# A change to a kernel

A Trainium2 kernel in raw Bass. Each change is traced through the code before it is run; then its result is given, and at the end why.

## The inputs

From the reference program:

~~~python
D_MODEL = 1024
BATCH = 1
SEQ = 1024
DEPTH = 1
DEC_BATCH = 8
DEC_SEQ = 1
PAST_LEN = 2048
PAGE_SIZE = 128
HEAD_DIM = 64
GLA_HEADS = 4
GLA_LOWRANK = 16
GLA_TAU = 16.0
GLA_CHUNK = 64
NSA_HEADS = 8
NSA_KV_HEADS = 2
NSA_GROUP = NSA_HEADS // NSA_KV_HEADS
CMP_BLOCK = 32
CMP_STRIDE = 16
CMP_HIDDEN = 64
SEL_BLOCK = 64
SEL_RATIO = SEL_BLOCK // CMP_STRIDE
SEL_TOPK = 16
WINDOW = 512
NSA_QBLOCK = 128
FORCE_SCORE = 1.0e4
MLSTM_HEADS = 4
MLSTM_CHUNK = 64
CONV_WIDTH = 4
D_FF = 4 * D_MODEL
EPS = 1e-6
GLA_W = GLA_HEADS * HEAD_DIM
NSA_W = NSA_HEADS * HEAD_DIM
KV_W = NSA_KV_HEADS * HEAD_DIM
MLSTM_W = MLSTM_HEADS * HEAD_DIM
MIX_W = GLA_W + NSA_W + MLSTM_W
IN_SPLITS = (GLA_W, GLA_W, GLA_W, GLA_W, GLA_LOWRANK,
             NSA_W, KV_W, KV_W, KV_W, KV_W, KV_W, KV_W, 3 * NSA_HEADS,
             MLSTM_W, MLSTM_W, MLSTM_HEADS, MLSTM_HEADS, MLSTM_W)
IN_W = sum(IN_SPLITS)
kernel_name = 'hybrid_gla_nsa_mlstm_step'
~~~

The reference program's inputs, by name, type and shape:

~~~text
x_prompt: float32 [1, 1024, 1024]
x_sample: float32 [8, 1, 1024]
cache_nsa_kv: float32 [1, 160, 128, 4, 2, 64]
cache_nsa_win: float32 [1, 8, 512, 2, 2, 64]
state_gla: float32 [1, 8, 4, 64, 64]
state_mlstm_c: float32 [1, 8, 4, 64, 64]
state_mlstm_n: float32 [1, 8, 4, 64]
state_mlstm_m: float32 [1, 8, 4]
state_mlstm_conv: float32 [1, 8, 3, 256]
page_table: int32 [8, 16]
norm1_g: float32 [1, 1024]
w_in: float32 [1, 1024, 3120]
gla_a_w: float32 [1, 16, 256]
gla_a_b: float32 [1, 256]
gla_norm_g: float32 [1, 64]
nsa_qk_g: float32 [1, 4, 64]
nsa_gate_b: float32 [1, 24]
cmp_pe: float32 [1, 2, 32, 64]
cmp_w1: float32 [1, 2, 32, 64, 64]
cmp_b1: float32 [1, 2, 64]
cmp_w2: float32 [1, 2, 64, 64]
cmp_b2: float32 [1, 2, 64]
ml_conv_w: float32 [1, 4, 256]
ml_conv_b: float32 [1, 256]
ml_wq: float32 [1, 4, 64, 64]
ml_wk: float32 [1, 4, 64, 64]
ml_gate_b: float32 [1, 2, 4]
ml_norm_g: float32 [1, 64]
ml_skip: float32 [1, 256]
w_out: float32 [1, 1024, 1024]
norm2_g: float32 [1, 1024]
w_up: float32 [1, 1024, 4096]
w_down: float32 [1, 4096, 1024]
~~~

## The kernel

This version passes the check below. Parts that the changes do not touch are left out, as marked.

~~~python
import concourse.bass as bass
from concourse import mybir
from contextlib import ExitStack
F32 = mybir.dt.float32
F32R = mybir.dt.float32r
U32 = mybir.dt.uint32
I32 = mybir.dt.int32
ACT = mybir.ActivationFunctionType
ALU = mybir.AluOpType
AX = mybir.AxisListType
ds = bass.ds
P = 128
D = 1024
T = 1024
NS = 8
TT = T + NS
NT = 3
TC = TT // NT
KD = D // P
TQ = T // P
# ... lines 21 to 42 left out
        last = nc.tensor.matmul(out, wL, mH, start=False, stop=(k == n - 1))
    return last
GQ, GK, GV, GR, GA = 0, 256, 512, 768, 1024
NQ, NG, MU, MV, MI, MF, MO = 1040, 2320, 2344, 2600, 2856, 2860, 2864
HP = 2
CH = 128
NCH = T // CH
NB = T // 16 - 1
# ... lines 51 to 57 left out
def project_and_prepare(nc, io, keep):
# ... lines 59 to 61 left out
    xTd = io["xT"].rearrange("(k p) t -> p k t", p=P)
    zT, zS = io["zT"], io["zS"]
    ident, ones, eps, hold = keep["ident"], keep["ones"], keep["eps"], keep["hold"]
    nat, gnat = keep["rows_nat"], keep["gates_nat"]
    kcmp, vcmp = keep["kcmpT"], keep["vcmp"]
    decay, vnat, mqk, mknat = keep["decay"], keep["v_nat"], keep["mqk"], keep["mk_nat"]
    R, RN, uact = keep["rows"], keep["rows_cols"], keep["uact"]
    cbias, w2, b2, g4 = keep["cbias"], keep["w2"], keep["b2"], keep["g4"]
    seq = lambda s, third: 2 * third + s if s < 2 else 3 * s + third
    whole = lambda s: seq(s, 2) + 1
    ring = lambda s: 0 if s == 0 else (s - 2) % 4
    cols = [slice(third * TC, (third + 1) * TC) for third in range(NT)]
    with ExitStack() as ctx:
# ... lines 75 to 80 left out
        zb = sb("zb", [P, 4, TT])
        zsb = sb("zsb", [NS, 512])
# ... lines 83 to 85 left out
        wc, bc, stT = sb("wc", [P, HP, 4]), sb("bc", [P, HP]), sb("stT", [P, HP, NS, 3])
# ... lines 87 to 89 left out
        hi, hid, sg = (sb(n, [64, 2, 2, 64]) for n in ("hi", "hid", "sg"))
# ... lines 91 to 97 stand in the diff
        t1, t2 = A[:, 0:TT], A[:, TT:2 * TT]
        gi, gf, t4 = (A[0:4, 3 * D + n * T:3 * D + (n + 1) * T] for n in range(3))
# ... lines 100 to 102 left out
        um = B[:, 0:HP * (3 + TT)].rearrange("p (k t) -> p k t", k=HP)
# ... lines 104 to 108 left out
        N = [ctx.enter_context(nc.psum_tensor(f"pn{i}", [P, 512], F32)) for i in range(2)]
        XT, SUM = (L[0], L[1], L[2], N[0]), N[1]
        x_in, xt_stored = ([sem(f"{n}{i}") for i in range(3)] for n in ("x_in", "xt_stored"))
        ss_ready, ssb_ready, sum_done, rms_ready, rstd_ready, g_in, const_ready, set_ready = (
            sem(n) for n in ("ss_ready", "ssb_ready", "sum_done", "rms_ready", "rstd_ready", "g_in", "const_ready", "set_ready"))
        xt_done, xt_copied, hc_ready, hH_ready, hL_ready, wH_ready, wL_ready, raw_in = (
            sem(n) for n in ("xt_done", "xt_copied", "hc_ready", "hH_ready", "hL_ready", "wH_ready", "wL_ready", "raw_in"))
        z_done, z_copied, z_stored, gates_stored = sem("z_done"), sem("z_copied"), [sem(f"z_stored{i}") for i in range(4)], sem("gates_stored")
        small_in, bd_in, w1_in, rows_in = sem("small_in"), sem("bd_in"), sem("w1_in"), sem("rows_in")
        la_done, ls_abs, ls_ln, ls_min, scanned = sem("la_done"), sem("ls_abs"), sem("ls_ln"), sem("ls_min"), sem("scanned")
        um_kept, em_ready, rows_ready, mm_kept, gates_ready = (
            sem(n) for n in ("um_kept", "em_ready", "rows_ready", "mm_kept", "gates_ready"))
        conv_done, sig_done, u_ready, mqk_done, mqk_copied = (sem(n) for n in ("conv_done", "sig_done", "u_ready", "mqk_done", "mqk_copied"))
        n_done, n_copied, zs_stored = sem("n_done"), sem("n_copied"), sem("zs_stored")
        cb_done, cb_ready, hid_done, hi_copied, hid_ready, act_sig, act_ready = (
            sem(n) for n in ("cb_done", "cb_ready", "hid_done", "hi_copied", "hid_ready", "act_sig", "act_ready"))
        kc_done, kc_copied, kss_done, krt_ready, vc_done, vc_copied = (
            sem(n) for n in ("kc_done", "kc_copied", "kss_done", "krt_ready", "vc_done", "vc_copied"))
        sq_ready, ssq_done, rt_ready, qn_ready, out_done = (
            sem(n) for n in ("sq_ready", "ssq_done", "rt_ready", "qn_ready", "out_done"))
# ... lines 129 to 131 left out
        with nc.Block() as block:
            @block.gpsimd
            def _(pool):
# ... lines 135 to 159 left out
                nc.gpsimd.tensor_copy(umtail[:, :, :], um[:, :, T:T + 3]).then_inc(um_kept, 1)
            @block.sync
            def _(sp):
                def load_weights(s):
                    sp.wait_ge(wL_ready, s)
                    sp.dma_start(raw[:, :, :], w_in[:, :, COLUMNS[s]:COLUMNS[s] + P]).then_inc(raw_in, 16)
# ... lines 166 to 172 stand in the diff
                sp.dma_start(g1[:, :], io["norm1_g"].rearrange("l (k p) -> p (l k)", p=P)).then_inc(g_in, 16)
                for t in range(3):
                    sp.dma_start(xin[:, t, :], x_p[t * P:(t + 1) * P, :]).then_inc(x_in[t], 16)
                sp.wait_ge(set_ready, 1)
                for at, n, to in GATES:
                    sp.dma_start(raw[:, :, to:to + n], w_in[:, :, at:at + n]).then_inc(raw_in, 16)
                for t in range(3, TQ + 1):
                    n, src = (P, x_p[t * P:(t + 1) * P, :]) if t < TQ else (NS, x_s[:, :])
# ... lines 181 to 192 stand in the diff
                sp.dma_start(gbias[:, :], io["ml_gate_b"].rearrange("l k h -> h (l k)")).then_inc(small_in, 16)
                sp.dma_start(st_nat, io["state_mlstm_conv"].rearrange("l s j c -> (l s j) c")).then_inc(small_in, 16)
                sp.dma_start(pe_nat, io["cmp_pe"].rearrange("l s r d -> (l s r) d")).then_inc(small_in, 16)
                for hp in range(HP):
                    sp.dma_start(wc[:, hp, :], io["ml_conv_w"][0, :, hp * P:(hp + 1) * P].rearrange("j p -> p j")).then_inc(small_in, 16)
                sp.dma_start(bc[:, :], io["ml_conv_b"].rearrange("l (k p) -> p (l k)", p=P)).then_inc(small_in, 16)
                for half in range(2):
                    sp.dma_start(g4[half * 64:half * 64 + 64, :], io["nsa_qk_g"].rearrange("l k d -> d (l k)")).then_inc(small_in, 16)
                sp.dma_start(w2[:, :, :], io["cmp_w2"].rearrange("l s e d -> e (l s) d")).then_inc(small_in, 16)
                sp.dma_start(b1[:, :], io["cmp_b1"].rearrange("l s e -> e (l s)")).then_inc(small_in, 16)
# ... lines 203 to 210 stand in the diff
                sp.wait_ge(set_ready, 2)
# ... lines 212 to 233 left out
                load_weights(7)
                sp.wait_ge(w1_in, 16 * 16)
                sp.dma_start(io["w1S"][:, :], V[:, :]).then_inc(out_done, 16)
                load_weights(8)
                sp.wait_ge(mm_kept, 1)
# ... lines 239 to 247 stand in the diff
                load_weights(14)
                store_qk(1, 10)
                load_weights(15)
                store_qk(2, 11)
                sp.wait_ge(n_copied, 23)
                sp.dma_start(io["out2"].rearrange("l b (i p) k h d -> p (l b i) (k h d)", p=P), nat[:, 0:TQ, 0:512]).then_inc(out_done, 16)
                load_weights(16)
# ... lines 255 to 260 stand in the diff
                load_weights(18)
                store_qk(5, 14)
                for s in range(19, 25):
                    load_weights(s)
# ... lines 265 to 278 left out
            def _(pe):
# ... lines 280 to 296 left out
                def product(s, third):
                    pe.wait_ge(wH_ready, s + 1)
                    pe.wait_ge(wL_ready, s + 1)
                    if s < 2:
                        pe.wait_ge(hL_ready, 3 * third + 3)
                    n = seq(s, third)
                    if n >= 3:
                        pe.wait_ge(z_copied, n - 2)
                    split_product(nc, Z[n % 3][:, 0:TC], [(winH[:, s % 2, k, :], winL[:, s % 2, k, :]) for k in range(KD)],
                                  [(hH[:, k, cols[third]], hL[:, k, cols[third]]) for k in range(KD)]).then_inc(z_done, 1)
                def decay_rows(hp):
                    if hp:
                        pe.wait_ge(ls_abs, NT)
                        pe.wait_ge(ls_min, NT)
# ... lines 311 to 323 stand in the diff
                def mlstm_rows(idx):
                    if idx == 0:
                        pe.wait_ge(u_ready, HP)
                    for third in range(NT):
                        if idx:
                            pe.wait_ge(mqk_copied, (idx - 1) * NT + third + 1)
                        nc.tensor.matmul(L[third][:, 0:TC], bd[:, idx, :], uact[:, idx % 2, cols[third]],
                                         start=True, stop=True).then_inc(mqk_done, 1)
# ... lines 332 to 339 left out
                def row_sums(n):
                    if n:
                        pe.wait_ge(rt_ready, 3 * n)
                    pe.wait_ge(sq_ready, n + 1)
                    for third in range(NT):
                        nc.tensor.matmul(L[third][:, 0:TC], blk1[:, :], qt[:, n % 2, cols[third]],
                                         start=True, stop=True).then_inc(ssq_done, 1)
# ... lines 347 to 396 left out
                last.then_inc(n_done, 1)
# ... lines 398 to 400 left out
                product(5, 1)
# ... lines 402 to 426 stand in the diff
                            rws, c = slice(slot * 64, slot * 64 + 64), slot * 32 + half * 16 + r
# ... lines 428 to 446 stand in the diff
                for h in range(2):
# ... lines 448 to 498 stand in the diff
                        product(s, third)
            @block.scalar
            def _(act):
# ... lines 502 to 508 left out
                    nc.scalar.activation(sq[0:n, :], xin[0:n, t % 3, :], ACT.Square, accum_out=ss[0:n, t % 2:t % 2 + 1]).then_inc(ss_ready, 1)
# ... lines 510 to 520 stand in the diff
                    n = P if t < TQ else NS
                    act.wait_ge(hc_ready, t + 1)
                    nc.scalar.activation(hH[:, :, t * P:t * P + n], hc[:, t % 2, :, 0:n], ACT.Copy).then_inc(hH_ready, 1)
# ... lines 524 to 526 left out
                def high_weights(s):
                    act.wait_ge(raw_in, RAW0 + 16 * s)
                    if s >= 2:
                        act.wait_ge(z_done, whole(s - 2))
                    nc.scalar.activation(winH[:, s % 2, :, :], raw[:, :, :], ACT.Copy).then_inc(wH_ready, 1)
                def store_z(s):
                    act.wait_ge(z_copied, whole(s))
                    act.dma_start(zT[COLUMNS[s]:COLUMNS[s] + P, :], zb[:, ring(s), :]).then_inc(z_stored[ring(s)], 16)
# ... lines 535 to 544 left out
# ... lines 545 to 556 stand in the diff
                        nc.scalar.activation(mqk[:, idx, cols[third]], L[third][:, 0:TC], ACT.Copy,
                                             scale=1.0 if idx < 2 else HD ** -0.5).then_inc(mqk_copied, 1)
                def hidden_out(slot):
                    act.wait_ge(hid_done, slot + 1)
                    for h in range(2):
                        last = nc.scalar.activation(hi[:, slot, h, :], L[h][64:128, slot * 64:slot * 64 + 64], ACT.Copy)
                    last.then_inc(hi_copied, 1)
                def square(n, s):
                    if n >= 2:
                        act.wait_ge(qn_ready, n - 1)
                    act.wait_ge(z_copied, whole(s))
                    nc.scalar.activation(qt[:, n % 2, :], zb[:, ring(s), :], ACT.Square).then_inc(sq_ready, 1)
# ... lines 569 to 575 left out
                for t in range(TQ + 1):
# ... lines 577 to 579 left out
                    if t:
# ... lines 581 to 587 stand in the diff
                act.wait_ge(z_copied, whole(0))
                act.dma_start(zT[MI:MI + 4, :], zb[64:68, 0, :]).then_inc(gates_stored, 16)
                act.dma_start(zT[MF:MF + 4, :], zb[96:100, 0, :]).then_inc(gates_stored, 16)
                high_weights(3)
# ... lines 592 to 613 left out
                nc.scalar.activation(gnat[0:NS, 8, :], naturals[0:NS, 192:216], ACT.Copy).then_inc(n_copied, 1)
                act.wait_ge(em_ready, 1)
                nc.scalar.activation(R[64:68, :], fc, ACT.Exp).then_inc(rows_ready, 1)
                nc.scalar.activation(R[96:100, :], mm[:, 1:1 + T], ACT.Exp, scale=-1.0).then_inc(rows_ready, 1)
# ... lines 618 to 676 stand in the diff
                high_weights(16)
                square(5, 14)
# ... lines 679 to 699 stand in the diff
            @block.vector
            def _(dve):
# ... lines 702 to 709 left out
                def gained(t):
                    n = P if t < TQ else NS
# ... lines 712 to 718 stand in the diff
                    dve.wait_ge(hH_ready, t + 1)
                    nc.vector.tensor_tensor(hL[:, :, t * P:t * P + n], hc[:, t % 2, :, 0:n], hH[:, :, t * P:t * P + n].bitcast(F32),
                                            ALU.subtract).then_inc(hL_ready, 1)
                    dve.wait_ge(rms_ready, t + 1)
                    nc.vector.reciprocal(rstd[:, t * P:t * P + n], rstd[:, t * P:t * P + n]).then_inc(rstd_ready, 1)
                def low_weights(s):
                    dve.wait_ge(wH_ready, s + 1)
                    nc.vector.tensor_tensor(winL[:, s % 2, :, :], raw[:, :, :], winH[:, s % 2, :, :].bitcast(F32), ALU.subtract).then_inc(wL_ready, 1)
                def scale_z(s, third):
                    n = seq(s, third)
                    if s < 2:
                        dve.wait_ge(rstd_ready, 3 * third + 3)
                    dve.wait_ge(z_done, n + 1)
                    dst = um[:, s - 1, 3 + third * TC:3 + (third + 1) * TC] if s in (1, 2) else zb[:, ring(s), cols[third]]
                    nc.vector.tensor_tensor(dst, Z[n % 3][:, 0:TC], rstd[:, cols[third]], ALU.mult).then_inc(z_copied, 1)
# ... lines 734 to 755 left out
                def gate_sums():
                    nc.vector.tensor_tensor_scan(fc, resets[0:4, :, :].rearrange("p i t -> p (i t)"), gf, 0.0, ALU.mult, ALU.add)
                    nc.vector.drain()
                    nc.vector.tensor_tensor(R[0:4, :], fc, mm[:, 1:1 + T], ALU.subtract).then_inc(rows_ready, 1)
                    nc.vector.tensor_tensor(R[32:36, :], gi, fc, ALU.subtract).then_inc(rows_ready, 1)
# ... lines 761 to 763 left out
# ... lines 764 to 785 stand in the diff
                def hidden_sum(slot):
                    dve.wait_ge(hi_copied, slot + 1)
                    for h in range(2):
                        last = nc.vector.tensor_tensor(hid[:, slot, h, 0:NB], L[h][0:64, slot * 64:slot * 64 + NB], hi[:, slot, h, 1:NB + 1], ALU.add)
                    last.then_inc(hid_ready, 1)
# ... lines 791 to 800 left out
                for t in range(TQ + 1):
# ... lines 802 to 805 left out
# ... lines 806 to 813 stand in the diff
# ... lines 814 to 828 left out
                low_weights(4)
                scale_z(3, 0)
# ... lines 831 to 837 stand in the diff
# ... lines 838 to 840 left out
# ... lines 841 to 903 stand in the diff
# ... lines 904 to 938 left out
FULL, WIN, CMP = 1, 2, 0
FIRST_TILE = lambda i, branch: 0 if branch == FULL else max(0, i - 4)
TILES = lambda i, branch: i + 1 if branch == FULL else min(i + 1, 5)
# ... lines 942 to 949 left out
        ring = 0
# ... lines 951 to 996 left out
                         io["zS"][s, NQ + tile * P:NQ + (tile + 1) * P].rearrange("(h d) -> h d", h=2)).then_inc(loaded, 16)
# ... lines 998 to 1001 left out
    ident, nat, gnat, kcmp, vcmp, oT = (keep[k] for k in ("ident", "rows_nat", "gates_nat", "kcmpT", "vcmp", "nsaT"))
# ... lines 1003 to 1333 left out
    ident, vnat, decay, onat = (keep[k] for k in ("ident", "v_nat", "decay", "onat"))
    q2, gbias, qbd, q64, gates, rows_of, of_rows, pages, sTa, hid = (
        at[k] for k in ("q2", "gbias", "qbd", "q64", "gates", "rows_of", "of_rows", "pages", "sTa", "hid"))
# ... lines 1337 to 1709 left out
    zT, zS = io["zT"], io["zS"]
# ... lines 1711 to 1716 left out
        rws, hp = slice((h % 2) * 64, (h % 2) * 64 + 64), h // 2
# ... lines 1718 to 1730 left out
    ident, w2, cbias, b2 = keep["ident"], keep["w2"], keep["cbias"], keep["b2"]
# ... lines 1732 to 1756 left out
        last = nc.gpsimd.tensor_copy(b2k[rws, :], b2[:, 0:1])
# ... lines 1758 to 1765 left out
def mlstm_prompt(nc, io, keep, at):
    ident, vnat, mqk, mknat, R, RN, hs = (keep[k] for k in ("ident", "v_nat", "mqk", "mk_nat", "rows", "rows_cols", "hs"))
    with ExitStack() as ctx:
# ... lines 1769 to 1780 left out
        pa, pn, pd, pc = (ctx.enter_context(nc.psum_tensor(n, [P, 512], F32)) for n in ("pam", "pnm", "pdm", "pcm"))
# ... lines 1782 to 1907 left out
    ident, eps, ones, mixS, mqd, dcd = (keep[k] for k in ("ident", "eps", "ones", "mixS", "mqk_dec", "decay_dec"))
    onat, hs, RN, uact = (keep[k] for k in ("onat", "hs", "rows_cols", "uact"))
# ... lines 1910 to 1912 left out
        at[n] for n in ("win", "qp", "own8", "pick64", "oN", "q64", "kwn", "v_new", "gates", "rows_of", "of_rows"))
# ... lines 1914 to 1917 left out
        lf, mt, wc, wl, em = (sb(n, [P, HP, NS]) for n in ("lf", "mt", "wcd", "wld", "emd"))
# ... lines 1919 to 2174 left out
    ident, eps, ones, g4, b2, mixS = (keep[k] for k in ("ident", "eps", "ones", "g4", "b2", "mixS"))
    qp, ip, own8, pick64, oN, w2d, cb, b2k = (at[n] for n in ("qp", "ip", "own8", "pick64", "oN", "w2d", "cb", "b2k"))
    q64, gates, rows_of, of_rows, ksn, v_new, sTa, hid = (
        at[k] for k in ("q64", "gates", "rows_of", "of_rows", "ksn", "v_new", "sTa", "hid"))
# ... lines 2179 to 2249 left out
                def weigh(b):
                    pe.wait_ge(pt_copied, b + 1)
                    for r in range(b * 4, b * 4 + 4):
                        for half in range(2):
                            g = half * 2 + r % 2
                            last = nc.tensor.matmul(VC1[g * 32:g * 32 + 32, :], pT[:, r, half * 32:half * 32 + 32], vall[:, half * 4:half * 4 + 4, r, :],
                                                    start=(r < 2), stop=(r >= 14))
                    if b == 3:
                        last.then_inc(av_done, 1)
# ... lines 2259 to 2473 left out
    ident, eps, ones, uact, onat, nsaT, hs, mixS, pool_flat = (
        keep[k] for k in ("ident", "eps", "ones", "uact", "onat", "nsaT", "hs", "mixS", "onat_flat"))
# ... lines 2476 to 2692 left out
                def square(third, k):
                    if k == 0:
                        if third == 2:
                            act.wait_ge(sum_done, 1)
                        dst = acc[:, third % 2, :]
                    else:
                        free = (KD - 1) * third + max(0, k - 2)
                        if free:
                            act.wait_ge(acc_done, free)
                        dst = sqt[:, k % 2, :]
                    nc.scalar.activation(dst, x2[third][:, k, :], ACT.Square).then_inc(sq_ready, 1)
# ... lines 2704 to 2932 left out
        keep = {"ident": sb("ident", [P, P]), "eps": sb("eps", [P, 1]), "ones": sb("ones", [P, P])}
        keep.update({
            "g4": sb("g4", [P, 4]), "cbias": sb("cbias", [64, 2]), "w2": sb("w2", [64, 2, HD]), "b2": sb("b2", [64, 65]),
            "uact": sb("uact", [P, HP, TT]), "rows_cols": sb("rows_cols", [P, NCH, 16]),
            "mqk_dec": sb("mqk_dec", [P, 4, NS]), "decay_dec": sb("decay_dec", [P, HP, NS]),
# ... lines 2938 to 2994 left out
~~~

## The check

Each version is built for the chip and then run in the instruction-level simulator with its race detector on. The run must end, and the outputs must be finite and agree with the reference within bounds. A version can fail by a data race, a semaphore race, a deadlock, NaN or inf, wrong values, a read of memory that it has not written, or a refusal by the build. The simulator fills memory that was never written with NaN and refuses most reads of bytes that still belong to an earlier tile. The race detector takes semaphore waits and drains, with what follows from them, as order. Queue order serves between TensorE's matmuls and transposes, except in the row-tile case below; on another engine it does not order a compute instruction's write after an earlier compute instruction's read, whatever the distance. It also counts as data races, when nothing orders them, two engines on one PSUM bank and 32-partition quadrant, reads included; two matmuls from different row tiles of one tiling mode into one bank and quadrant; and two Pool instructions in which different Q7 cores both read or both write the same 16 partitions, the cores being counted from each operand's start partition. A wait on an engine's compute instruction covers its earlier compute instructions. Most reads of SBUF or PSUM bytes last written under another tensor's name are refused, padding included.

## Change 1, to the kernel above

~~~diff
--- before.py
+++ after.py
@@ -91,7 +91,8 @@
         ksq, krt = sb("ksq", [64, 2, 64]), sb("krt", [64, 2, 64])
         A, B, C, V, E = (hold[:, at:at + n] for at, n in ((HOLD_A, 6912), (HOLD_B, 2080), (HOLD_C, 2048), (HOLD_D, 4096), (HOLD_E, 4128)))
         xin = A[:, 0:3 * D].rearrange("p (s d) -> p s d", s=3)
-        xTr = A[:, 3 * D:6 * D].rearrange("p (s k t) -> p s k t", s=3, k=KD)
+        xTr = [area[:, at:at + D].rearrange("p (k t) -> p k t", k=KD)
+               for area, at in [(V, n * D) for n in range(4)] + [(A, n * D) for n in range(3, 6)]]
         ssb = A[:, 6 * D:6 * D + 2 * P].rearrange("p (s t) -> p s t", s=2)
         sq = C[:, 0:D]
         hc = E[:, 0:2 * D].rearrange("p (s k t) -> p s k t", s=2, k=KD)
@@ -166,7 +167,7 @@
                 def store_x(t):
                     n = P if t < TQ else NS
                     sp.wait_ge(xt_copied, 2 * t + 2)
-                    sp.dma_start(xTd[:, :, t * P:t * P + n], xTr[:, t % 3, :, 0:n]).then_inc(xt_stored[t % 3], 16)
+                    sp.dma_start(xTd[:, :, t * P:t * P + n], xTr[t % 7][:, :, 0:n]).then_inc(xt_stored[min(t, 2)], 16)
                 def store_qk(n, s):
                     sp.wait_ge(qn_ready, n + 1)
                     sp.dma_start(io["qkT"][QK_ROWS[n] * P:QK_ROWS[n] * P + P, :], zb[:, ring(s), :]).then_inc(q_stored[n], 16)
@@ -181,12 +182,13 @@
                     sp.wait_ge(xt_done, t - 2)
                     sp.wait_ge(ss_ready, t - 2)
                     sp.dma_start(xin[0:n, t % 3, :], src).then_inc(x_in[t % 3], 16)
-                    store_x(t - 3)
-                    if t == 6:
+                    if t == 4:
                         load_weights(1)
-                for t in range(TQ - 2, TQ + 1):
+                    if t in (5, 6):
+                        store_x(t - 5)
+                load_weights(2)
+                for t in range(2, TQ + 1):
                     store_x(t)
-                load_weights(2)
                 sp.dma_start(aw[:, :], io["gla_a_w"].rearrange("l k n -> (l k) n")).then_inc(small_in, 16)
                 sp.dma_start(ab[:, :], io["gla_a_b"].rearrange("l (j p) -> p (l j)", p=P)).then_inc(small_in, 16)
                 sp.dma_start(ngb[:, :], io["nsa_gate_b"].rearrange("l k -> k l")).then_inc(small_in, 16)
@@ -203,8 +205,9 @@
                 sp.dma_start(b2[:, 0:1], io["cmp_b2"][0, 0:1, :].rearrange("l d -> d l")).then_inc(small_in, 16)
                 sp.dma_start(b2[0:1, 1:65], io["cmp_b2"][0, 1:2, :]).then_inc(bd_in, 16)
                 sp.wait_ge(gates_stored, 32)
-                for i in range(3):
-                    sp.wait_ge(xt_stored[i], 16 * 3)
+                sp.wait_ge(xt_stored[0], 16)
+                sp.wait_ge(xt_stored[1], 16)
+                sp.wait_ge(xt_stored[2], 16 * (TQ - 1))
                 sp.dma_start(gi, zT[MI:MI + 4, 0:T]).then_inc(rows_in, 16)
                 sp.dma_start(gf, zT[MF:MF + 4, 0:T]).then_inc(rows_in, 16)
                 load_weights(3)
@@ -239,9 +242,6 @@
                 sp.dma_start(io["out12"].rearrange("l b h -> h (l b)"), mmtail[:, :]).then_inc(out_done, 16)
                 for s in range(9, 12):
                     load_weights(s)
-                sp.wait_ge(n_copied, 17)
-                sp.dma_start(zS[:, NQ + 7 * P:NQ + 8 * P], nat[0:NS, TQ, 384:512]).then_inc(out_done, 16)
-                sp.dma_start(zS[:, NQ + 9 * P:NQ + 10 * P], nat[0:NS, TQ, 640:768]).then_inc(out_done, 16)
                 load_weights(12)
                 load_weights(13)
                 store_qk(0, 9)
@@ -255,6 +255,8 @@
                 store_qk(3, 12)
                 sp.dma_start(io["out4"].rearrange("l b (i p) k h d -> p (l b i) (k h d)", p=P), nat[:, 4:TQ, 512:768]).then_inc(out_done, 16)
                 load_weights(17)
+                sp.dma_start(zS[:, NQ + 7 * P:NQ + 8 * P], nat[0:NS, TQ, 384:512]).then_inc(out_done, 16)
+                sp.dma_start(zS[:, NQ + 9 * P:NQ + 10 * P], nat[0:NS, TQ, 640:768]).then_inc(out_done, 16)
                 store_qk(4, 13)
                 sp.dma_start(io["out3"].rearrange("l b t k h d -> (l b t) (k h d)"), nat[0:NS, TQ, 0:512]).then_inc(out_done, 16)
                 sp.dma_start(io["out5"][0, :, 511, :, :, :].rearrange("b k h d -> b (k h d)"), nat[0:NS, TQ, 512:768]).then_inc(out_done, 16)
@@ -311,13 +313,16 @@
                     for third in range(NT):
                         nc.tensor.matmul(L[third][:, 0:TC], aw[:, hp * P:(hp + 1) * P], zb[0:16, 0, cols[third]],
                                          start=True, stop=True).then_inc(la_done, 1)
-                def turn_tile(b, tile, decoded):
-                    for half in range(2):
-                        pe.wait_ge(n_copied, b + half - 1)
-                        for c in range(4):
-                            i = half * 4 + c
-                            last = nc.tensor.transpose(N[(b + half) % 2][:, c * P:(c + 1) * P], tile[:, i * P:(i + 1) * P], ident[:, :])
-                        last.then_inc(n_done, 1)
+                def turn_first(b, tile):
+                    pe.wait_ge(n_copied, b - 1)
+                    for c in range(4):
+                        last = nc.tensor.transpose(N[b % 2][:, c * P:(c + 1) * P], tile[:, c * P:(c + 1) * P], ident[:, :])
+                    last.then_inc(n_done, 1)
+                def turn_rest(b, tile, decoded):
+                    pe.wait_ge(n_copied, b)
+                    for c in range(4):
+                        last = nc.tensor.transpose(N[(b + 1) % 2][:, c * P:(c + 1) * P], tile[:, (c + 4) * P:(c + 5) * P], ident[:, :])
+                    last.then_inc(n_done, 1)
                     if decoded:
                         pe.wait_ge(n_copied, b + 1)
                         nc.tensor.transpose(N[b % 2][0:NS, 0:P], tile[:, T:TT], ident[:, :]).then_inc(n_done, 1)
@@ -402,25 +407,7 @@
                 product(5, 2)
                 pe.wait_ge(ls_abs, 2 * NT)
                 pe.wait_ge(ls_min, 2 * NT)
-                pe.wait_ge(bd_in, 16 * 9)
-                product(6, 0)
-                mlstm_rows(0)
-                product(6, 1)
-                mlstm_rows(1)
-                product(6, 2)
-                mlstm_rows(2)
-                product(7, 0)
-                mlstm_rows(3)
-                product(7, 1)
-                pe.wait_ge(rows_ready, 4)
-                for half in range(2):
-                    pe.wait_ge(n_copied, 2 + half)
-                    for c in range(4):
-                        i = half * 4 + c
-                        last = nc.tensor.transpose(N[(3 + half) % 2][:, c * P:(c + 1) * P], R[:, i * P:(i + 1) * P], ident[:, :])
-                    last.then_inc(n_done, 1)
                 pe.wait_ge(w1_in, 16 * 16)
-                pe.wait_ge(mqk_copied, 4 * NT)
                 for half in range(2):
                     for r in range(16):
                         for slot in range(2):
@@ -428,19 +415,30 @@
                             last = nc.tensor.matmul(L[slot][0:64, 256:257], w1[rws, slot, r // 8, r % 8, half, :], peT[rws, c:c + 1],
                                                     start=(half == 0 and r == 0), stop=(half == 1 and r == 15))
                 last.then_inc(cb_done, 1)
-                product(7, 2)
+                product(6, 0)
                 pe.wait_ge(cb_ready, 1)
                 block_hidden(0, 5)
-                turn_tile(5, zb[:, ring(5), :], True)
-                product(8, 0)
+                product(6, 1)
+                turn_first(3, zb[:, ring(5), :])
+                product(6, 2)
+                turn_rest(3, zb[:, ring(5), :], True)
+                product(7, 0)
                 pe.wait_ge(z_copied, whole(6))
                 pe.wait_ge(hid_ready, 1)
                 block_hidden(1, 6)
-                turn_tile(8, zb[:, ring(6), :], True)
+                product(7, 1)
+                turn_first(6, zb[:, ring(6), :])
+                product(7, 2)
+                turn_rest(6, zb[:, ring(6), :], True)
+                product(8, 0)
+                pe.wait_ge(rows_ready, 4)
+                for half in range(2):
+                    pe.wait_ge(n_copied, 8 + half)
+                    for c in range(4):
+                        i = half * 4 + c
+                        last = nc.tensor.transpose(N[(9 + half) % 2][:, c * P:(c + 1) * P], R[:, i * P:(i + 1) * P], ident[:, :])
+                    last.then_inc(n_done, 1)
                 product(8, 1)
-                turn_tile(11, zb[:, ring(7), :], True)
-                product(8, 2)
-                product(9, 0)
                 pe.wait_ge(act_ready, 1)
                 nc.tensor.matmul(L[2][0:64, 0:2 * NB], w2[:, 0, :], hid[:, 0, :, 0:NB], start=True, stop=True).then_inc(kc_done, 1)
                 pe.wait_ge(act_ready, 2)
@@ -448,51 +446,63 @@
                     nc.tensor.matmul(L[0][0:NB, h * 64:h * 64 + 64], hid[:, 1, h, 0:NB], w2[:, 1, :], start=True, stop=False)
                     last = nc.tensor.matmul(L[0][0:NB, h * 64:h * 64 + 64], ones[0:1, 0:NB], b2[0:1, 1:65], start=False, stop=True)
                 last.then_inc(vc_done, 1)
-                product(9, 1)
+                product(8, 2)
                 pe.wait_ge(kc_copied, 2)
                 nc.tensor.matmul(L[1][0:64, 0:2 * NB], blk1[0:64, 0:64], ksq[:, :, 0:NB], start=True, stop=True).then_inc(kss_done, 1)
-                turn_tile(14, zb[:, ring(8), :], True)
-                product(9, 2)
-                product(10, 0)
-                product(10, 1)
+                turn_first(11, zb[:, ring(7), :])
+                product(9, 0)
+                turn_rest(11, zb[:, ring(7), :], True)
+                pe.wait_ge(bd_in, 16 * 9)
                 pe.wait_ge(vc_copied, 1)
                 pe.wait_ge(krt_ready, 1)
+                mlstm_rows(0)
+                product(9, 1)
+                mlstm_rows(1)
+                product(9, 2)
+                mlstm_rows(2)
+                product(10, 0)
+                mlstm_rows(3)
+                product(10, 1)
+                turn_first(14, zb[:, ring(8), :])
+                product(10, 2)
+                turn_rest(14, zb[:, ring(8), :], True)
+                product(11, 0)
+                pe.wait_ge(mqk_copied, 4 * NT)
                 row_sums(0)
-                product(10, 2)
-                product(11, 0)
-                row_sums(1)
                 product(11, 1)
                 product(11, 2)
+                row_sums(1)
                 product(12, 0)
-                row_sums(2)
                 product(12, 1)
                 pe.wait_ge(qn_ready, 1)
-                turn_tile(17, zb[:, ring(9), :], True)
+                turn_first(17, zb[:, ring(9), :])
+                row_sums(2)
                 product(12, 2)
+                turn_rest(17, zb[:, ring(9), :], True)
                 product(13, 0)
+                pe.wait_ge(qn_ready, 2)
+                turn_first(20, zb[:, ring(10), :])
+                product(13, 1)
                 row_sums(3)
-                product(13, 1)
-                pe.wait_ge(qn_ready, 2)
-                turn_tile(20, zb[:, ring(10), :], True)
+                turn_rest(20, zb[:, ring(10), :], True)
                 product(13, 2)
-                product(14, 0)
-                row_sums(4)
-                product(14, 1)
-                product(14, 2)
-                product(15, 0)
-                row_sums(5)
-                product(15, 1)
-                product(15, 2)
+                for s in (14, 15):
+                    product(s, 0)
+                    product(s, 1)
+                    row_sums(s - 10)
+                    product(s, 2)
                 for n, s in enumerate((16, 17, 18, 19)):
                     product(s, 0)
                     pe.wait_ge(z_copied, whole(s - 1))
-                    turn_tile(23 + 3 * n, zb[:, ring(s - 1), :], True)
+                    turn_first(23 + 3 * n, zb[:, ring(s - 1), :])
                     product(s, 1)
+                    turn_rest(23 + 3 * n, zb[:, ring(s - 1), :], True)
                     product(s, 2)
                 for n, s in enumerate((20, 21)):
                     product(s, 0)
-                    turn_tile(35 + 2 * n, mqk[:, 2 + n, :], False)
+                    turn_first(35 + 2 * n, mqk[:, 2 + n, :])
                     product(s, 1)
+                    turn_rest(35 + 2 * n, mqk[:, 2 + n, :], False)
                     product(s, 2)
                 for s in range(22, NSLOT):
                     for third in range(NT):
@@ -510,11 +520,11 @@
                 def turned(t):
                     n = P if t < TQ else NS
                     act.wait_ge(xt_done, t + 1)
-                    if t >= 3:
-                        act.wait_ge(xt_stored[t % 3], 16 * (t // 3))
-                        act.wait_ge(hc_ready, t - 2)
+                    if t >= 7:
+                        act.wait_ge(xt_stored[t - 7], 16)
+                        act.wait_ge(hc_ready, t - 6)
                     for half in range(2):
-                        nc.scalar.activation(xTr[:, t % 3, half * 4:half * 4 + 4, 0:n],
+                        nc.scalar.activation(xTr[t % 7][:, half * 4:half * 4 + 4, 0:n],
                                              XT[2 * (t % 2) + half][:, :].rearrange("p (k t) -> p k t", k=4)[:, :, 0:n],
                                              ACT.Copy).then_inc(xt_copied, 1)
                 def high_rows(t):
@@ -545,12 +555,16 @@
                 def taken(b):
                     act.wait_ge(n_done, b + 1)
                     return N[b % 2]
-                def rows_out(b, dst, col, decoded):
-                    for half in range(2):
-                        nc.scalar.activation(dst[:, half * 4:half * 4 + 4, col:col + P],
-                                             taken(b + half)[:, :].rearrange("p (i d) -> p i d", i=4), ACT.Copy).then_inc(n_copied, 1)
+                def first_out(b, dst, col):
+                    nc.scalar.activation(dst[:, 0:4, col:col + P], taken(b)[:, :].rearrange("p (i d) -> p i d", i=4), ACT.Copy).then_inc(n_copied, 1)
+                def rest_out(b, dst, col, decoded):
+                    nc.scalar.activation(dst[:, 4:8, col:col + P], taken(b + 1)[:, :].rearrange("p (i d) -> p i d", i=4),
+                                         ACT.Copy).then_inc(n_copied, 1)
                     if decoded is not None:
                         nc.scalar.activation(decoded, taken(b + 2)[0:NS, 0:P], ACT.Copy).then_inc(n_copied, 1)
+                def sigmoid_of_convolved(hp):
+                    act.wait_ge(conv_done, hp + 1)
+                    nc.scalar.activation(um[:, hp, 0:TT], uact[:, hp, :], ACT.Sigmoid).then_inc(sig_done, 1)
                 def mlstm_out(idx):
                     for third in range(NT):
                         act.wait_ge(mqk_done, idx * NT + third + 1)
@@ -581,7 +595,7 @@
                         high_rows(t - 1)
                     if t == 2:
                         high_weights(0)
-                    if t == 5:
+                    if t == 4:
                         high_weights(1)
                 high_rows(TQ)
                 high_weights(2)
@@ -618,59 +632,65 @@
                 nc.scalar.activation(mmtail[:, :], mm[:, T:T + 1], ACT.Copy).then_inc(mm_kept, 1)
                 high_weights(6)
                 store_z(4)
+                high_weights(7)
+                hidden_out(0)
                 act.wait_ge(um_kept, 1)
-                for hp in range(HP):
-                    act.wait_ge(conv_done, hp + 1)
-                    nc.scalar.activation(um[:, hp, 0:TT], uact[:, hp, :], ACT.Sigmoid).then_inc(sig_done, 1)
-                high_weights(7)
-                act.wait_ge(scanned, HP)
-                mlstm_out(0)
-                mlstm_out(1)
+                sigmoid_of_convolved(0)
+                first_out(3, nat, 0)
                 high_weights(8)
-                mlstm_out(2)
-                mlstm_out(3)
-                nc.scalar.drain()
-                nc.scalar.activation(keep["mqk_dec"][:, :, :], mqk[:, :, T:TT], ACT.Copy)
-                for half in range(2):
-                    nc.scalar.activation(RN[:, half * 4:half * 4 + 4, :].rearrange("p i (k h) -> p i k h", h=4),
-                                         taken(3 + half)[:, :].rearrange("p (i k c) -> p i k c", i=4, k=4)[:, :, :, 0:4],
-                                         ACT.Copy).then_inc(n_copied, 1)
+                rest_out(3, nat, 0, nat[0:NS, TQ, 0:P])
+                sigmoid_of_convolved(1)
+                hidden_out(1)
+                first_out(6, nat, P)
                 high_weights(9)
-                hidden_out(0)
-                rows_out(5, nat, 0, nat[0:NS, TQ, 0:P])
-                hidden_out(1)
-                rows_out(8, nat, P, nat[0:NS, TQ, P:2 * P])
+                rest_out(6, nat, P, nat[0:NS, TQ, P:2 * P])
                 act.wait_ge(cb_ready, 1)
                 for slot in range(2):
                     act.wait_ge(hid_ready, slot + 1)
                     nc.scalar.activation(sg[:, slot, :, 0:NB], hid[:, slot, :, 0:NB], ACT.Sigmoid,
                                          bias=cbias[:, slot:slot + 1]).then_inc(act_sig, 1)
-                rows_out(11, nat, 3 * P, nat[0:NS, TQ, 3 * P:4 * P])
-                high_weights(10)
+                for half in range(2):
+                    nc.scalar.activation(RN[:, half * 4:half * 4 + 4, :].rearrange("p i (k h) -> p i k h", h=4),
+                                         taken(9 + half)[:, :].rearrange("p (i k c) -> p i k c", i=4, k=4)[:, :, :, 0:4],
+                                         ACT.Copy).then_inc(n_copied, 1)
                 act.wait_ge(kc_done, 1)
                 kv = L[2][0:64, 0:2 * NB].rearrange("p (h n) -> p h n", h=2)
                 nc.scalar.activation(kcmp[:, :, 0:NB], kv, ACT.Identity, bias=b2[:, 0:1]).then_inc(kc_copied, 1)
                 nc.scalar.activation(ksq[:, :, 0:NB], kv, ACT.Square, bias=b2[:, 0:1]).then_inc(kc_copied, 1)
                 act.wait_ge(vc_done, 1)
                 nc.scalar.activation(vcmp[0:NB, :, :], L[0][0:NB, 0:128].rearrange("p (h d) -> p h d", h=2), ACT.Copy).then_inc(vc_copied, 1)
+                high_weights(10)
                 act.wait_ge(kss_done, 1)
                 nc.scalar.activation(krt[:, :, 0:NB], L[1][0:64, 0:2 * NB].rearrange("p (h n) -> p h n", h=2), ACT.Sqrt,
                                      scale=1.0 / HD, bias=eps[0:64, :]).then_inc(krt_ready, 1)
-                rows_out(14, nat, 5 * P, nat[0:NS, TQ, 5 * P:6 * P])
+                first_out(11, nat, 3 * P)
+                rest_out(11, nat, 3 * P, nat[0:NS, TQ, 3 * P:4 * P])
+                act.wait_ge(scanned, HP)
+                mlstm_out(0)
+                mlstm_out(1)
                 high_weights(11)
+                mlstm_out(2)
+                act.wait_ge(u_ready, HP)
                 square(0, 9)
+                mlstm_out(3)
+                nc.scalar.drain()
+                nc.scalar.activation(keep["mqk_dec"][:, :, :], mqk[:, :, T:TT], ACT.Copy)
+                first_out(14, nat, 5 * P)
+                high_weights(12)
+                rest_out(14, nat, 5 * P, nat[0:NS, TQ, 5 * P:6 * P])
+                square(1, 10)
                 roots(0)
-                high_weights(12)
-                square(1, 10)
+                high_weights(13)
                 roots(1)
-                high_weights(13)
                 square(2, 11)
+                first_out(17, nat, 2 * P)
                 roots(2)
-                rows_out(17, nat, 2 * P, nat[0:NS, TQ, 2 * P:3 * P])
                 high_weights(14)
+                rest_out(17, nat, 2 * P, nat[0:NS, TQ, 2 * P:3 * P])
                 square(3, 12)
+                first_out(20, nat, 4 * P)
                 roots(3)
-                rows_out(20, nat, 4 * P, nat[0:NS, TQ, 4 * P:5 * P])
+                rest_out(20, nat, 4 * P, nat[0:NS, TQ, 4 * P:5 * P])
                 high_weights(15)
                 square(4, 13)
                 roots(4)
@@ -679,21 +699,16 @@
                 roots(5)
                 high_weights(17)
                 act.wait_ge(zs_stored, 32)
-                rows_out(23, vnat, 0, zsb[:, 0:P])
-                high_weights(18)
-                rows_out(26, vnat, P, zsb[:, P:2 * P])
-                high_weights(19)
-                rows_out(29, vnat, 2 * P, zsb[:, 2 * P:3 * P])
-                high_weights(20)
-                rows_out(32, vnat, 3 * P, zsb[:, 3 * P:4 * P])
-                high_weights(21)
+                for n, s in enumerate((18, 19, 20, 21)):
+                    first_out(23 + 3 * n, vnat, n * P)
+                    rest_out(23 + 3 * n, vnat, n * P, zsb[:, n * P:(n + 1) * P])
+                    high_weights(s)
                 store_z(19)
-                rows_out(35, mknat, 0, None)
-                high_weights(22)
-                store_z(20)
-                rows_out(37, mknat, P, None)
-                high_weights(23)
-                store_z(21)
+                for n, s in enumerate((22, 23)):
+                    first_out(35 + 2 * n, mknat, n * P)
+                    rest_out(35 + 2 * n, mknat, n * P, None)
+                    high_weights(s)
+                    store_z(s - 2)
                 high_weights(24)
                 for s in range(22, NSLOT):
                     store_z(s)
@@ -712,7 +727,7 @@
                     dve.wait_ge(xt_copied, 2 * t + 2)
                     if t >= 2:
                         dve.wait_ge(hH_ready, t - 1)
-                    nc.vector.tensor_tensor(hc[:, t % 2, :, 0:n], xTr[:, t % 3, :, 0:n],
+                    nc.vector.tensor_tensor(hc[:, t % 2, :, 0:n], xTr[t % 7][:, :, 0:n],
                                             g1[:, :].unsqueeze(2).broadcast_to([P, KD, n]), ALU.mult).then_inc(hc_ready, 1)
                 def low_rows(t):
                     n = P if t < TQ else NS
@@ -764,22 +779,21 @@
                     nc.vector.tensor_tensor(fc.rearrange("p (i t) -> p i t", t=CH), fc.rearrange("p (i t) -> p i t", t=CH),
                                             mm[:, 0:T].rearrange("p (i t) -> p i t", t=CH)[:, :, 0:1].broadcast_to([4, NCH, CH]),
                                             ALU.add).then_inc(em_ready, 1)
-                def convolve(hp):
-                    if hp == 0:
-                        dve.wait_ge(n_copied, 1)
-                        dve.wait_ge(set_ready, 2)
-                    nc.vector.tensor_scalar(uact[:, hp, 0:T], um[:, hp, 0:T], wc[:, hp, 0:1], bc[:, hp:hp + 1], ALU.mult, ALU.add)
-                    nc.vector.tensor_scalar(uact[:, hp, T:TT], stT[:, hp, :, 0], wc[:, hp, 0:1], bc[:, hp:hp + 1], ALU.mult, ALU.add)
-                    nc.vector.drain()
-                    for j in range(1, 4):
+                def convolve(hp, taps):
+                    if taps[0] == 0:
+                        nc.vector.tensor_scalar(uact[:, hp, 0:T], um[:, hp, 0:T], wc[:, hp, 0:1], bc[:, hp:hp + 1], ALU.mult, ALU.add)
+                        nc.vector.tensor_scalar(uact[:, hp, T:TT], stT[:, hp, :, 0], wc[:, hp, 0:1], bc[:, hp:hp + 1], ALU.mult, ALU.add)
+                    for j in taps:
+                        if j == 0:
+                            continue
+                        nc.vector.drain()
                         nc.vector.scalar_tensor_tensor(out=uact[:, hp, 0:T], in0=um[:, hp, j:j + T], scalar=wc[:, hp, j:j + 1],
                                                        in1=uact[:, hp, 0:T], op0=ALU.mult, op1=ALU.add)
                         old = stT[:, hp, :, j] if j < 3 else um[:, hp, 3 + T:3 + TT]
                         last = nc.vector.scalar_tensor_tensor(out=uact[:, hp, T:TT], in0=old, scalar=wc[:, hp, j:j + 1],
                                                               in1=uact[:, hp, T:TT], op0=ALU.mult, op1=ALU.add)
-                        if j < 3:
-                            nc.vector.drain()
-                    last.then_inc(conv_done, 1)
+                    if taps[-1] == 3:
+                        last.then_inc(conv_done, 1)
                 def weigh(hp):
                     dve.wait_ge(sig_done, hp + 1)
                     nc.vector.tensor_tensor(uact[:, hp, :], uact[:, hp, :], um[:, hp, 0:TT], ALU.mult).then_inc(u_ready, 1)
@@ -806,8 +820,9 @@
                     nc.vector.drain()
                     if t == 2:
                         low_weights(0)
+                    if t == 4:
+                        low_weights(1)
                     if t == 5:
-                        low_weights(1)
                         scale_z(0, 0)
                     if t == 6:
                         scale_z(1, 0)
@@ -831,7 +846,6 @@
                 decays(0)
                 scale_z(3, 1)
                 smaller(1)
-                convolve(0)
                 scale_z(3, 2)
                 low_weights(5)
                 decays(1)
@@ -841,63 +855,67 @@
                 gate_sums()
                 scale_z(4, 2)
                 low_weights(6)
-                convolve(1)
                 scale_z(5, 0)
-                weigh(0)
-                weigh(1)
+                dve.wait_ge(n_copied, 1)
+                convolve(0, (0, 1))
                 scale_z(5, 1)
+                convolve(0, (2, 3))
                 scale_z(5, 2)
                 low_weights(7)
-                dve.wait_ge(la_done, 2 * NT)
-                dve.wait_ge(gates_stored, 32)
-                dve.wait_ge(n_copied, 2)
-                for third in range(NT):
-                    scale_z(6, third)
-                low_weights(8)
-                dve.wait_ge(z_stored[1], 16)
-                scale_z(7, 0)
-                scale_z(7, 1)
                 dve.wait_ge(cb_done, 1)
                 for slot in range(2):
                     last = nc.vector.tensor_tensor(cbias[:, slot:slot + 1], L[slot][0:64, 256:257], b1[:, slot:slot + 1], ALU.add)
                 last.then_inc(cb_ready, 1)
+                dve.wait_ge(la_done, 2 * NT)
+                dve.wait_ge(gates_stored, 32)
+                dve.wait_ge(n_copied, 2)
+                scale_z(6, 0)
+                convolve(1, (0, 1))
+                scale_z(6, 1)
+                convolve(1, (2, 3))
+                scale_z(6, 2)
+                low_weights(8)
+                hidden_sum(0)
+                dve.wait_ge(z_stored[1], 16)
+                scale_z(7, 0)
+                weigh(0)
+                scale_z(7, 1)
+                weigh(1)
                 scale_z(7, 2)
                 low_weights(9)
+                hidden_sum(1)
                 dve.wait_ge(z_stored[2], 16)
                 scale_z(8, 0)
-                hidden_sum(0)
-                scale_z(8, 1)
-                hidden_sum(1)
-                scale_z(8, 2)
-                low_weights(10)
-                dve.wait_ge(hid_done, 1)
-                dve.wait_ge(n_copied, 8)
-                scale_z(9, 0)
                 nc.vector.drain()
                 for slot in range(2):
                     dve.wait_ge(act_sig, slot + 1)
                     nc.vector.scalar_tensor_tensor(out=hid[:, slot, :, 0:NB], in0=hid[:, slot, :, 0:NB], scalar=cbias[:, slot:slot + 1],
                                                    in1=sg[:, slot, :, 0:NB], op0=ALU.add, op1=ALU.mult).then_inc(act_ready, 1)
+                scale_z(8, 1)
+                scale_z(8, 2)
+                low_weights(10)
+                dve.wait_ge(hid_done, 1)
+                dve.wait_ge(n_copied, 6)
+                scale_z(9, 0)
                 scale_z(9, 1)
+                dve.wait_ge(krt_ready, 1)
+                nc.vector.reciprocal(krt[:, :, 0:NB], krt[:, :, 0:NB])
+                nc.vector.drain()
+                nc.vector.scalar_tensor_tensor(out=kcmp[:, :, 0:NB], in0=kcmp[:, :, 0:NB], scalar=g4[0:64, 1:2], in1=krt[:, :, 0:NB],
+                                               op0=ALU.mult, op1=ALU.mult)
                 scale_z(9, 2)
                 low_weights(11)
                 dve.wait_ge(hid_done, 2)
-                dve.wait_ge(n_copied, 11)
-                scale_z(10, 0)
-                dve.wait_ge(krt_ready, 1)
-                nc.vector.reciprocal(krt[:, :, 0:NB], krt[:, :, 0:NB])
-                nc.vector.drain()
-                nc.vector.scalar_tensor_tensor(out=kcmp[:, :, 0:NB], in0=kcmp[:, :, 0:NB], scalar=g4[0:64, 1:2], in1=krt[:, :, 0:NB],
-                                               op0=ALU.mult, op1=ALU.mult)
-                scale_z(10, 1)
-                scale_z(10, 2)
+                dve.wait_ge(n_copied, 9)
+                for third in range(NT):
+                    scale_z(10, third)
                 low_weights(12)
                 dve.wait_ge(n_copied, 14)
                 scale_z(11, 0)
+                scale_z(11, 1)
                 normal(0, 9, 0)
-                scale_z(11, 1)
+                scale_z(11, 2)
                 normal(0, 9, 1)
-                scale_z(11, 2)
                 low_weights(13)
                 normal(0, 9, 2)
                 dve.wait_ge(n_copied, 17)
~~~

### Trace

**1. Hunks, in order.**
- xTr: three slots in A become seven. Slots 0-3 are V[0:4096], slots 4-6 are A[3D:6D].
- store_x: indexes t % 7 and increments xt_stored[min(t, 2)].
- sp: load_weights(1) at t == 4, store_x(0) and (1) at t = 5, 6, load_weights(2) before store_x(2..8). End waits are 16, 16, 16*(TQ-1). The two zS stores move after load_weights(17).
- pe: turn_tile is split into first and rest. The cb matmuls, hidden blocks and key/value rows go early, the R transposes get b = 9, 10, mlstm_rows goes late, row_sums shifts.
- act: turned waits from t >= 7; outputs are split; the sigmoid is a helper; the order follows pe.
- dve: convolve takes taps and loses set_ready 2; weigh, cbias and hidden_sum move; n_copied thresholds become 6 and 9.

**2. xTr slots.** t = 0..3 use V at 0, 1024, 2048, 3072, ending at 4096, exactly V's width. t = 4, 5, 6 use A at 3072, 4096, 5120. t = 7, 8 reuse V slots 0 and 1. turned(7) waits `xt_stored[t - 7], 16` (store 0) and hc_ready 1 (the dve read of slot 0); turned(8) waits store 1 and hc_ready 2. xt_stored[2] collects t = 2..8, seven stores, 112, equal to 16*(TQ-1). It is waited only at its full total, so partial DMA increments cannot mislead that wait.

**3. Does anything else write V early?** io["w1S"] is stored from V, so w1 lives there. Its loads, and the places of st_nat and pe_nat, are in left-out lines. If the loads stand in sp lines 212-233, they follow the xt_stored waits and gates_stored 32. The latter follows z_copied whole(0) = 5, hence scale_z(0,2), which is after dve's gained(8). That position would be safe. Whether they stand there is not printed.

**4. Start-up waits.** sp at t = 4 waits wL_ready 1. low_weights(0) is at dve t = 2 and high_weights(0) at act t = 2, neither needing x tile 4. That tile's load is issued first anyway. act t = 4 wants raw_in for slot 1, issued then. store_x(0), store_x(1) come at t = 5, 6, before act's turned(7), turned(8) need them. load_weights(2) needs low_weights(1), at dve t = 4. No cycle.

**5. The dropped set_ready 2.** convolve(0) now follows low_weights(6), which waits wH_ready 7, which waits slot 6's raw load. sp issues that load between `sp.wait_ge(set_ready, 2)` and load_weights(7). The order survives by that chain. n_copied 1 is still awaited for stT.

**6. convolve taps.** (0,1): two tensor_scalar, drain, tap 1. (2,3): drain, tap 2, drain, tap 3, then conv_done. Every accumulation on uact has a drain before it. sigmoid(0) overwrites um[:,0] after conv_done 1 and um_kept; convolve(1) reads only um[:,1].

**7. cb moved forward.** It writes L[0], L[1] column 256. The earlier decay rows in L were read by act and dve; ls_abs 6 and ls_min 6 close those reads. w1_in 256 is awaited. peT's writer is left out; whether its copy precedes act's sixth ls_abs is not printed. block_hidden(0,5) needs zb of slot 5: product(6,0) gives only z_copied 16, but cb_ready comes on dve after scale_z(5,2), so its wait covers z_copied 18.

**8. Progress around slots 6 and 7.** dve waits cb_done after low_weights(7); pe reaches cb after product(5,2). act: high_weights(7), hidden_out(0), sigmoid(0), first_out(3). turn_first(3) waits n_copied 2, already met, and dve has already done convolve(0). high_weights(8) needs z_done 21, which is product(6,2), issued before turn_rest(3). turn_rest waits n_copied 3, then 4, from first_out(3). sigmoid(1) follows convolve(1), done before scale_z(6,2). weigh(1) waits sig_done 2 without any need of product(7,2). hidden_out(1) needs block_hidden(1,6), which has z_copied 21 and hid_ready 1.

**9. Transpose numbering.** b = 3, 4, 5; 6, 7, 8; R at 9, 10; 11-13; 14-16; 17-19; 20-22. R waits n_copied 8 for N[1] (b = 7) and 9 for N[0] (b = 8). turn_first(11) waits 10, its rest waits 11 then 12. act produces in that order. Ring reuse on dve: slot 9 over 5 needs 6, slot 10 over 6 needs 9, slot 11 over 7 needs 14, slot 12 over 8 needs 17. All match.

**10. Compressed keys and L.** dve's hid update waits act_sig; act needs hid_ready 2, given after low_weights(9). kc takes L[2] after act_ready 1, vc takes L[0] after act_ready 2, kss takes L[1] after kc_copied 2. Then mlstm_rows(0) overwrites L[0..2]: kc_copied 2, `pe.wait_ge(vc_copied, 1)` and `pe.wait_ge(krt_ready, 1)` cover the three readers, and hid_ready lies behind act_ready. No bank is shared by two engines at once.

**11. mlstm and row sums.** mlstm_rows(1) after product(9,1) wants mqk_copied 1..3, from mlstm_out(0) after rest_out(11). high_weights(11) wants z_done 30, product(9,2), issued after rows(1), whose output act has just taken. mlstm_rows(3) wants 7..9 from mlstm_out(2), after high_weights(11). row_sums(0) waits mqk_copied 12. square(0,9) waits u_ready, so any sharing of qt with um is ordered. roots(0) follows row_sums(0), which does not need square(1). normal(0,9,0) comes after scale_z(11,1), whose product follows row_sums(0).

**12. Could `pe.wait_ge(qn_ready, 2)` before product(13,1) lock?** It needs normal(1,10,2) before scale_z(13,1) on dve. For n = 0 the printed third part precedes slot 12's scaling; slot 13's lines are left out, with no printed contradiction. first_out(20) gives n_copied 21 before roots(3), and row_sums(3) stands before turn_rest(20), so both sides advance. Blocks 23-38 alternate alike; store_z(s - 2) gives 20 and 21 as before.

**13. zS stores.** They read copies b = 13 and b = 16; the earlier n_copied 23 wait covers both. Removing the n_copied 17 wait leaves no reader uncovered, since load_weights has its own.

**14. Weighing.** No printed line yields a fault. The riskiest new access is xTr in V against the w1 loads, closed by the xt_stored and gates_stored waits only if those loads stand after them; next come peT and the hidden dve order. The forecast is a pass.

Verdict before the run: it passes the check (chance of passing: 77 in 100).

### Result

The version passed the check.

## Why change 1 passed

A near version deadlocked:

~~~text
DeadlockException: Deadlock detected!
simulate(): machine quiescent with 6 timeline(s) still parked — deadlock:
  Core 0: ACT waits for SP, SP waits for ACT.
  The program has branches, so an instruction said to be still to come may never run.
  Core 0: ACT is stuck at I-3068 (EventSemaphore, just before kernel.py:542): project_raw_in (Sem121) is 240 and must be >= 256. SP I-209 (DMACopy, kernel.py:166) would add 16, but comes 2 instructions after I-206, where SP is stuck; 12 more instructions would add to it.
[cut]
~~~

From that version to this one:

~~~diff
--- before.py
+++ after.py
@@ -243,7 +243,4 @@
                 for s in range(9, 12):
                     load_weights(s)
-                sp.wait_ge(n_copied, 17)
-                sp.dma_start(zS[:, NQ + 7 * P:NQ + 8 * P], nat[0:NS, TQ, 384:512]).then_inc(out_done, 16)
-                sp.dma_start(zS[:, NQ + 9 * P:NQ + 10 * P], nat[0:NS, TQ, 640:768]).then_inc(out_done, 16)
                 load_weights(12)
                 load_weights(13)
@@ -259,4 +256,6 @@
                 sp.dma_start(io["out4"].rearrange("l b (i p) k h d -> p (l b i) (k h d)", p=P), nat[:, 4:TQ, 512:768]).then_inc(out_done, 16)
                 load_weights(17)
+                sp.dma_start(zS[:, NQ + 7 * P:NQ + 8 * P], nat[0:NS, TQ, 384:512]).then_inc(out_done, 16)
+                sp.dma_start(zS[:, NQ + 9 * P:NQ + 10 * P], nat[0:NS, TQ, 640:768]).then_inc(out_done, 16)
                 store_qk(4, 13)
                 sp.dma_start(io["out3"].rearrange("l b t k h d -> (l b t) (k h d)"), nat[0:NS, TQ, 0:512]).then_inc(out_done, 16)
~~~

The tightest place is where SP's loads meet ACT's split output copies. ACT now runs `first_out(14, nat, 5 * P)`, `high_weights(12)`, `rest_out(14, ...)`. Copies 14, 15 and 16 bring n_copied to 15, 16 and 17, so 17 comes only after `high_weights(12)`.

The near version still had `sp.wait_ge(n_copied, 17)` ahead of `load_weights(12)`. Its message shows project_raw_in at 240 with 256 needed. Each slot adds 16, so 240 is slot 11 and 256 is slot 12, with RAW0 at 64. SP I-209, a DMACopy that would add 16, stands behind I-206, where SP is stuck. The printed text does not name SP's semaphore; the differing lines make it n_copied.

This version drops that wait and puts both zS stores after `load_weights(17)`, behind the kept `sp.wait_ge(n_copied, 23)`. The stores read copies 13 and 16, finished at 14 and 17, so 23 covers them. That wait does not close a cycle: `rest_out(20, ...)` gives 23 before `high_weights(15)`, and load 16 is first needed later.

In the earlier passing kernel, `rows_out(14, ...)` stood whole before `high_weights(11)`, so the wait at 17 was harmless. The rule, from code and message: an in-order queue must not wait on a count that its peer gives only after needing this queue's later DMA.

On a chip. No chip run of this version is shown, and a pass in the simulator leaves that open.

The trace in hindsight. The forecast was right. Step 13 came nearest: it settled that n_copied 23 covers both stores, but it judged the removed wait only for readers. It never asked whether keeping 17 before `load_weights(12)` would lock against ACT's new `high_weights(12)` inside the pair, which is the risk the near version met. Steps 8, 9 and 11 traced the interleaving on PE, ACT and DVE soundly. Steps 3, 5, 7 and 12 leaned on left-out lines: the w1 loads, slot 6's load, the writer of peT, and DVE's order around slot 13. The pass settles those doubts for the checker.

To carry over. When an output step is split around a weight load on one engine, check each wait on its completion count in the queue issuing those loads: the wait must not precede the load that the split step now needs first.
